# A change to a kernel

A Trainium2 kernel in raw Bass. Each change is traced through the code before it is run; then its result is given, and at the end why.

## The inputs

From the reference program:

~~~python
D_MODEL = 1024
BATCH = 1
SEQ = 1024
DEPTH = 1
MEM_LEN = 256
LN_EPS = 1e-5
DN_ALPHA = (2.0 * DEPTH) ** 0.25
DN_BETA = (8.0 * DEPTH) ** -0.25
DIL_GROUPS = ((128, 1), (512, 4), (2048, 16))
N_DIL_GROUPS = 3
DIL_HEADS = 4
DIL_HEAD_DIM = 128
DIL_WIDTH = DIL_HEADS * DIL_HEAD_DIM
DIL_GROUP_COLS = N_DIL_GROUPS * DIL_HEADS * DIL_HEAD_DIM
DIL_QKV_COLS = 3 * DIL_GROUP_COLS
DIL_BLOCK = 128
REL_BUCKETS = 32
REL_MAX_DIST = 2048
HG_HEADS = 4
HG_DK = 128
HG_DV = 128
HG_WIDTH = HG_HEADS * HG_DV
HG_COLS = 4 * HG_WIDTH
HG_I_OFF = DIL_QKV_COLS + HG_WIDTH
HG_CHUNK = 64
MEM_HEADS = 4
MEM_HEAD_DIM = 128
MEM_WIDTH = MEM_HEADS * MEM_HEAD_DIM
N_BRANCHES = 3
GATE_COLS = N_BRANCHES * D_MODEL
IN_COLS = DIL_QKV_COLS + HG_COLS + MEM_WIDTH + GATE_COLS
IN_SPLITS = (DIL_QKV_COLS, DIL_QKV_COLS + HG_COLS, DIL_QKV_COLS + HG_COLS + MEM_WIDTH)
PEER_HEADS = 8
PEER_N_KEYS = 128
PEER_N_EXPERTS = PEER_N_KEYS * PEER_N_KEYS
PEER_DHALF = 128
PEER_DKEY = 2 * PEER_DHALF
def setup_inputs(seed: int = 0) -> dict:
    key = jax.random.key(seed)
    ks = jax.random.split(key, 18)
    f32 = jnp.float32
    def nrm(k, shape, scale):
        return jax.random.normal(k, shape, f32) * scale
    col_scale = np.ones((IN_COLS,), np.float32)
    col_scale[2 * DIL_GROUP_COLS:3 * DIL_GROUP_COLS] = DN_BETA
    col_scale[HG_I_OFF:HG_I_OFF + HG_WIDTH] = DN_BETA
    mem_scale = np.concatenate([np.ones((MEM_WIDTH,)), np.full((MEM_WIDTH,), DN_BETA)]).astype(np.float32)
    d_inv = D_MODEL ** -0.5
    return {
        'x': nrm(ks[0], (BATCH, SEQ, D_MODEL), 1.0),
        'mem': nrm(ks[1], (BATCH, MEM_LEN, D_MODEL), 1.0),
        'w_in': nrm(ks[2], (DEPTH, D_MODEL, IN_COLS), d_inv) * jnp.asarray(col_scale),
        'b_gate': nrm(ks[3], (DEPTH, GATE_COLS), 0.1),
        'w_mem_kv': nrm(ks[4], (DEPTH, D_MODEL, 2 * MEM_WIDTH), d_inv) * jnp.asarray(mem_scale),
        'rel_bias': nrm(ks[5], (REL_BUCKETS, N_DIL_GROUPS * DIL_HEADS), 0.3),
        'hgrn_lb': nrm(ks[6], (DEPTH + 1, HG_HEADS * HG_DK), 0.1),
        'hgrn_norm_w': 1.0 + nrm(ks[7], (DEPTH, HG_WIDTH), 0.05),
        'w_branch': nrm(ks[8], (DEPTH, N_BRANCHES, DIL_WIDTH, D_MODEL), DIL_WIDTH ** -0.5 * DN_BETA),
        'w_out': nrm(ks[9], (DEPTH, D_MODEL, D_MODEL), d_inv * DN_BETA),
        'ln1_g': 1.0 + nrm(ks[10], (DEPTH, D_MODEL), 0.05),
        'ln1_b': nrm(ks[11], (DEPTH, D_MODEL), 0.02),
        'w_peer_q': nrm(ks[12], (DEPTH, D_MODEL, PEER_HEADS * PEER_DKEY), d_inv),
        'peer_sub_keys': nrm(ks[13], (DEPTH, PEER_HEADS, 2, PEER_N_KEYS, PEER_DHALF), PEER_DHALF ** -0.5),
        'peer_u': nrm(ks[14], (DEPTH, PEER_N_EXPERTS, D_MODEL), d_inv),
        'peer_v': nrm(ks[15], (DEPTH, PEER_N_EXPERTS, D_MODEL), DN_BETA),
        'ln2_g': 1.0 + nrm(ks[16], (DEPTH, D_MODEL), 0.05),
        'ln2_b': nrm(ks[17], (DEPTH, D_MODEL), 0.02),
    }
def setup_inputs(seed=0):
    import zlib
    import numpy as np
    out = dict(_drawn_inputs(seed))
    spreads = {}
    factors = {'b_gate': 3.343, 'rel_bias': 3.58, 'hgrn_norm_w': 3.003, 'ln2_b': 2.881}
    for name, (base, spread) in spreads.items():
        noise = np.random.default_rng([zlib.crc32(name.encode()), seed]).standard_normal(out[name].shape)
        drawn = base * np.exp(spread * noise) if base else spread * noise
        out[name] = __import__('jax').numpy.asarray(drawn.astype(out[name].dtype))
    for name, factor in factors.items():
        out[name] = (out[name] * factor).astype(out[name].dtype)
    return out
~~~

## The kernel

This version passes the check below. Parts that the changes do not touch are left out, as marked.

~~~python
import math
from contextlib import ExitStack
import numpy as np
import concourse.bass as bass
from concourse import mybir
F32 = mybir.dt.float32
F32R = mybir.dt.float32r
U32 = mybir.dt.uint32
ALU = mybir.AluOpType
ACT = mybir.ActivationFunctionType
AX = mybir.AxisListType.X
P = 128
S = 1024
D = 1024
KD = D // P
HALF = 512
NHALF = S // HALF
NB = HALF // P
NH = 4
# ... lines 20 to 37 left out
TOK = 4
# ... lines 39 to 47 left out
E_ROWS = 4
E_GROUPS = SLOTS // E_ROWS
E_MID, E_OUT, E_PQ = 8, 8, 8
G_OUT = E_MID * (D // P) // E_ROWS
G_PQ = G_OUT + E_OUT * (D // P // 2) // E_ROWS
C_Q, C_K, C_V = 0, G * NH * P, 2 * G * NH * P
C_HG = 3 * G * NH * P
C_MQ = C_HG + 4 * NH * P
C_GATE = C_MQ + NH * P
HEAD_TILES = [("f", C_HG), ("i", C_HG + 512), ("hq", C_HG + 1024), ("g", C_HG + 1536), ("mq", C_MQ)]
for _g in range(G):
# ... lines 59 to 64 stand in the diff
NT = T_PQ + 2 * PH
LATER = NT // 2 - T_MID // 2
def bucket_constants():
    exact = BUCKETS // 2
    onehot = np.zeros((BUCKETS, G, 384), np.float32)
    mask = np.zeros((NH, G, 384), np.float32)
    for g, dil in enumerate(DIL):
        for y in range(384):
            delta = (255 if g < 2 else 63) - y
# ... lines 74 to 94 left out
class Steps:
    def __init__(self, sem, names, seed=1):
        self.sem = sem
        self.seed = seed
        self.names = names
        self.n = len(names)
        self.at = {name: i + 1 for i, name in enumerate(names)}
        assert len(self.at) == self.n, "two steps of one name"
        self.emitted = 0
    def after(self, name, it):
        return (it + self.seed) * self.n + self.at[name]
    def mark(self, name):
        assert self.names[self.emitted % self.n] == name, (self.names[self.emitted % self.n], name)
        self.emitted += 1
        return self.sem, 1
# ... lines 110 to 114 left out
        self.before = {}
# ... lines 116 to 120 left out
P:q1 Tv1 p0p p0c lb0 P:k2 pmp pmc pvm qk1a qk1b P:v2 pv0 ms P:q2 Tv2 qk2a qk2b
p1p p1c lb1 pv1 p2p p2c lb2 pv2""".split()
JOBS = [n for n in PE_HEAD if ":" not in n]
DVE_HEAD = """fa key gm scan d1 inat qe ke d2 kl scm qa vt0 s0 s1 s2 s3 s4 s5 s6 s7 s8
l0x l0y l0b mx0 mxma mxmb nmm vt1 rl0 lse0 ho1 rlm c0c cmc l1a l1b mx1 vt2 rl1 lse1
hout l2a l2b mx2 c1c rl2 lse2 c2c
m1 m2 md e1 e2 ew ea1 ea2 eo""".split()
ACT_HEAD = """f i hq sg mq ln e1 e1n k0 e2 e3 kln q0 vn0 k1 x0_0 x0_1 x0_2 x0_3 ln0 xm_0 xm_1 xm_2 xm_3
pn0 sq q1 pnm vn1 vmh c0p lbc0 k2 cmp ovm x1_0 x1_1 x1_2 x1_3 ln1 ov0 pn1 rs rx q2 vn2 c1p lbc1
x2_0 x2_1 x2_2 x2_3 ln2 pn2 ov1 c2p lbc2 ov2 me er1 er2""".split()
TILE_EVAC = {"f": ("A", "f"), "i": ("A", "i"), "hq": ("A", "hq"), "g": ("V", "gm"), "mq": ("A", "mq")}
for _g in range(G):
    TILE_EVAC |= {f"k{_g}": ("A", f"k{_g}"), f"v{_g}": ("V", f"vt{_g}"), f"q{_g}": ("A", f"q{_g}")}
JOB_EVAC = {
    "Ti": ("V", "inat"), "sc": ("V", "scm"), "Tkl": ("A", "kln"), "u0": ("V", "s7"), "u1": ("V", "s8"),
    "Tv0": ("A", "vn0"), "Tv1": ("A", "vn1"), "Tv2": ("A", "vn2"),
    "qk0a": ("V", "l0y"), "qk0b": ("V", "l0b"), "qma": ("A", "xm_1"), "qmb": ("A", "xm_3"),
    "qk1a": ("V", "l1a"), "qk1b": ("V", "l1b"), "qk2a": ("V", "l2a"), "qk2b": ("V", "l2b"),
    "ho": ("V", "ho1"), "ms": ("A", "rs"), "pmp": ("A", "cmp"), "pmc": ("V", "cmc"), "pvm": ("A", "ovm"),
    "p0p": ("A", "c0p"), "p0c": ("V", "c0c"), "p1p": ("A", "c1p"), "p1c": ("V", "c1c"),
    "p2p": ("A", "c2p"), "p2c": ("V", "c2c"), "lb0": ("A", "lbc0"), "lb1": ("A", "lbc1"), "lb2": ("A", "lbc2"),
    "pv0": ("A", "ov0"), "pv1": ("A", "ov1"), "pv2": ("A", "ov2"),
}
def layer(nc, A):
    x_d, out_d = A["x"], A["out"]
    w_in = A["w_in"].rearrange("l (k p) c -> p (l k) c", p=P)
    w_br = A["w_branch"].rearrange("l b (k p) c -> p (l b) k c", p=P)
# ... lines 148 to 160 left out
    wh_d = dram("wh_d", (T_MID, P, KD, P))
    wl_d = dram("wl_d", (T_MID, P, KD, P))
    qp_d = dram("qp_d", (NHALF, 2 * PH, P, HALF))
    h1_d = dram("h1_d", (NHALF * NB, P, D))
# ... lines 165 to 167 left out
    with ctx:
        def sem(name):
            return ctx.enter_context(nc.semaphore(name))
# ... lines 171 to 199 left out
        x_hi = at("x_hi", [P, KD, HALF], F32R)
        x_lo = at("x_lo", [P, KD, HALF], F32R)
# ... lines 202 to 238 left out
        o_hi = at("o_hi", [P, 3 * NH, HALF], F32R, offset=r_head)
        o_lo = at("o_lo", [P, 3 * NH, HALF], F32R)
        m_hi = at("m_hi", [P, KD, HALF], F32R)
        m_lo = at("m_lo", [P, KD, HALF], F32R)
        sgate = at("sgate", [P, 3, HALF])
        assert top[0] <= r_side
        macc = at("macc", [P, 2, HALF], offset=r_br)
# ... lines 246 to 286 left out
        mem_n = at("mem_n", [P, 2, D])
        mem_t = at("mem_t", [P, KD, MEM])
        wkv = at("wkv", [P, KD, HALF])
        wvv = over("wvv", "x_hi", [P, KD, HALF])
        x_n = [at("x_n0", [P, NB, D], offset=r_side), at("x_n1", [P, NB, D], offset=r_top)]
        table = at("table", [P, ROWS, P], offset=r_c)
        u_ring = at("u_ring", [P, U_ROWS, D])
        score_in = at("score_in", [P, 2, 4, P])
        v_ring = at("v_ring", [P, V_TILES, D])
        h1 = at("h1", [P, D])
        res2 = at("res2", [P, D])
        g2 = at("g2", [P, D])
        b2 = at("b2", [P, D])
# ... lines 300 to 310 left out
        split_v = [[nc.alloc_sbuf_tensor_at(f"split_v{part}_{i}", [P, D], F32R, offset=where["u_ring"] + (2 * i + part) * D * 4)
                    for part in range(2)] for i in range(2)]
        split_c = [nc.alloc_sbuf_tensor_at(f"split_c{i}", [P, 2, 2, P], F32R, offset=where[f"hot1_{i}"]) for i in range(2)]
        def late_topk_tiles(free):
            def lay(name, buf, skip, shape, dt=F32):
                return nc.alloc_sbuf_tensor_at(name + "_own", list(shape), dt, offset=where[buf] + skip)
# ... lines 317 to 338 left out
        assert where["hot1_1"] == where["hot1_0"] + 2 * D and where["bmv2"] + 32 + 4 * SLOTS <= where["coefe"]
        tk_tiles.append(late_topk_tiles(where["bmv2"] + 32))
        ps = [ctx.enter_context(nc.psum_tensor(f"ps{i}", [P, HALF], F32)) for i in range(6)]
# ... lines 342 to 354 left out
        hi_in = [sem(f"hi_in{i}") for i in range(2)]
        lo_in = [sem(f"lo_in{i}") for i in range(2)]
        hi_used = [sem(f"hi_used{i}") for i in range(2)]
        xn_in = sem("xn_in")
        stage = sem("stage")
        waited = sem("waited")
        PE = Steps(sem("pe_head"), PE_HEAD)
        V = Steps(sem("dve_head"), DVE_HEAD)
        AC = Steps(sem("act_head"), ACT_HEAD)
# ... lines 364 to 370 stand in the diff
        OA = Steps(sem("out_act"), "c0 c1".split())
        OV = Steps(sem("out_dve"), "r0 r1".split())
        res_in = sem("res_in")
        LV = Steps(sem("ln_dve"), [f"st{tb}" for tb in range(NB)] + [f"ag{tb}" for tb in range(NB)] + ["ep", "rc"]
                   + [f"{n}{tb}" for n in ("nm", "sg", "sb") for tb in range(NB)])
        LA = Steps(sem("ln_act"), ["sq"])
        h1_out = sem("h1_out")
        XP = Steps(sem("xt_pe"), [f"t{k}" for k in range(KD)])
        XA = Steps(sem("xt_act"), [f"hi{k}" for k in range(KD)])
        XV = Steps(sem("xt_dve"), [f"lo{k}" for k in range(KD)])
        QP = Steps(sem("pq_pe"), "Q0 Q1".split())
        QA = Steps(sem("pq_act"), "c0 c1".split())
        TP = Steps(sem("topk_pe"), [f"s{q}" for q in range(4)])
        TA = Steps(sem("topk_act"), ["ex"])
        TK = Steps(sem("topk_dve"), [f"{n}{q}" for q in range(4) for n in
                   "max at rest max2 at2 indf cand cmax cat crest cmax2 cat2 pos1_ pos2_ posf eq in got idx gsub".split()]
                   + "gsum grec gate".split())
# ... lines 388 to 393 left out
        e_in = [sem(f"e_in{s}") for s in range(E_ROWS)]
# ... lines 395 to 412 left out
        FA = Steps(sem("fin_act"), ["sq"], seed=0)
        FV = Steps(sem("fin_dve"), "st ag ep rc nm sg sb".split(), seed=0)
# ... lines 415 to 454 left out
        def cross(eng, n):
            eng.drain().then_inc(stage, 1)
            eng.wait_ge(stage, 3 * n)
# ... lines 458 to 461 left out
        def boundary(hf, k):
            return 2 + 6 * hf + k
        @block.sync
        def _(sp):
# ... lines 466 to 486 left out
            rep = bass.AP(tensor=bias_rows.tensor, offset=0, ap=[[384, G * NH], [0, P], [1, 384]])
# ... lines 488 to 490 left out
            with nc.allow_non_contiguous_dma(reason="rows of a diagonal-constant block"):
                for g in range(2):
                    for h in range(NH):
                        src = bass.AP(tensor=bias_skew.tensor, offset=(g * NH + h) * P * 384 + P - 1, ap=[[383, P], [1, 2 * P]])
                        sp.dma_start(tab[:, g * NH + h, :], src).then_inc(setup_dma, 16)
                        n += 1
                for h in range(NH):
                    for u in range(4):
                        src = bass.AP(tensor=bias_skew.tensor, offset=(2 * NH + h) * P * 384 + 31, ap=[[383, 32], [32, 2], [1, 32]])
# ... lines 500 to 517 left out
            def weight(b, m, src, k=KD):
                sp.wait_ge(w_split[b], 2 * m + 2)
                apart(sp)
                sp.dma_start(w_raw[b][:, 0:k, :], src).then_inc(w_landed[b], 16)
# ... lines 522 to 529 left out
            def stored(n):
                return [t[bass.ds(n, 1)].rearrange("a p k c -> (a p) k c") for t in (wh_d, wl_d)]
# ... lines 532 to 537 left out
            def load_queries(hf, tb, q):
# ... lines 539 to 541 left out
                sp.dma_start(tk_tiles[hf].qs[q % 2][:, :, :],
                             qp_d[hf, 4 * q:4 * q + 4, :, bass.ds(P * tb, P)].rearrange("a p t -> p a t")).then_inc(qs_in[q % 2], 16)
# ... lines 544 to 548 left out
            def edges(hf, h, it, g):
                sp.wait_ge(PE.sem, PE.after(f"pv{g}", it - 1))
                apart(sp)
                sp.wait_ge(V.sem, V.after(("l0b", "l1b", "l2b")[g], it - 1))
                apart(sp)
                if g == 0:
                    sp.dma_start(bias[:, 0, :], bias_tabs[1, bass.ds(h, 1)].rearrange("a p k -> (a p) k")).then_inc(edge_in[g], 16)
                sp.dma_start(bias[:, g + 1, :], bias_tabs[hf, bass.ds(g * NH + h, 1)].rearrange("a p k -> (a p) k")).then_inc(edge_in[g], 16)
                if hf == 1:
                    c = HALF - P if g == 0 else 0
                    sp.dma_start(kp[g][:, :], kspill[g, bass.ds(h, 1), :, c:HALF].rearrange("a p k -> (a p) k")).then_inc(edge_in[g], 16)
                    sp.dma_start(vp[g][:, :], vspill[g, bass.ds(h, 1), :, c:HALF].rearrange("a p k -> (a p) k")).then_inc(edge_in[g], 16)
            def load_ln(hf):
                sp.wait_ge(stage, 3 * boundary(hf, 2))
                sp.dma_start(res[:, :, :], x_d[0, hf * HALF:(hf + 1) * HALF, :].rearrange("(b p) d -> p b d", p=P)).then_inc(res_in, 16)
# ... lines 564 to 574 stand in the diff
                        load_ln(hf)
                    for t in range(2):
                        weight(t, skip + T_OUT // 2 + e, w_out[:, :, 2 * P * e + P * t:2 * P * e + P * t + P])
                with sp.Fori(0, PH) as e:
                    for t in range(2):
                        weight(t, skip + T_PQ // 2 + e, w_pq[:, :, bass.ds(2 * P * e + P * t, P)])
            def first_half():
                sp.wait_ge(stage, 3 * (boundary(0, 0) - 1))
                for h in range(NH):
# ... lines 584 to 590 left out
                for n in (T_MID - 2, T_MID - 1):
                    save(n)
                with sp.Fori(0, KD) as j:
                    for t in range(NT_MID):
                        mid_weight(0, j, t)
                late_weights(0, 0)
            def second_half():
                sp.wait_ge(stage, 3 * (boundary(1, 0) - 1))
                for b in range(2):
                    sp.wait_ge(w_saved[b], 32 * (T_MID // 2) + 32)
                load_topk()
                with sp.Fori(0, NH) as h:
                    for t, (name, c0) in enumerate(HEAD_TILES):
                        if t in (0, 1, 4, 7):
                            load_queries(0, h, (0, 1, 4, 7).index(t))
# ... lines 606 to 617 stand in the diff
                        mid_weight(LATER, j, t)
                late_weights(1, LATER)
            for hf in range(NHALF):
                if hf == 0:
                    first_half()
                else:
                    second_half()
                sp.wait_ge(stage, 3 * boundary(hf, 3))
                sp.dma_start(h1_d[NB * hf:NB * hf + NB].rearrange("b p d -> p b d"), res[:, :, :]).then_inc(h1_out, 16)
# ... lines 627 to 629 left out
                else:
                    sp.wait_ge(stage, 3 * boundary(1, 4))
# ... lines 632 to 648 left out
            for p in range(NBLK + 1):
                for i in range(NTILE):
# ... lines 651 to 656 left out
                    if i == PICK_TILE + HALF_T and p + 3 < NBLK:
# ... lines 658 to 661 left out
                        if p == 1:
                            sp.dma_start(g2[:, :], A["ln2_g"].to_broadcast([P, D])).then_inc(par_in, 16)
                            sp.dma_start(b2[:, :], A["ln2_b"].to_broadcast([P, D])).then_inc(par_in, 16)
# ... lines 665 to 677 left out
        def _(pool):
# ... lines 679 to 682 left out
            def split_lo_only(b, m, k=KD):
                pool.wait_ge(w_split[b], 2 * m + 3)
                pool.tensor_tensor(out=w_lo[b][:, 0:k, :], in0=w_raw[b][:, 0:k, :], in1=w_hi[b][:, 0:k, :].bitcast(F32),
                                   op=ALU.subtract).then_inc(w_split[b], 1)
            def split_hi_lo(b, m):
# ... lines 688 to 693 left out
                split_lo_only(b, m)
            def u_rows(first, last, group, slot):
                for k in range(first, last):
                    s, r, g = k % E_ROWS, k // E_ROWS % 2, group + k // E_ROWS
                    pool.wait_ge(e_dots, E_ROWS * g + s + 1)
                    if s == 0:
                        pool.wait_ge(e_blk, 48)
                        pool.tensor_copy(icole[:, r, :], pidxe[:, bass.ds(slot + k, E_ROWS)]).then_inc(e_idx, 1)
                        pool.wait_ge(e_idx, g + 1)
                    apart(pool)
                    pool.indirect_dma_start(out=e_ring[:, s, :], out_offset=None, in_=u_tab,
                                            in_offset=bass.IndirectOffsetOnAxis(ap=icole[:, r, s:s + 1], axis=0)).then_inc(e_in[s], 16)
            with pool.Fori(0, NH) as h:
                for t in range(NT_HEAD):
                    split_hi_lo(t % 2, NT_HEAD // 2 * h + t // 2)
            for hf in range(NHALF):
# ... lines 710 to 716 stand in the diff
                    for t in range(2):
                        split_lo_only(t, t0 + T_OUT // 2 + e)
                        if hf == 1:
                            u_rows(E_OUT * t // 2, E_OUT * (t + 1) // 2, G_OUT + E_OUT // E_ROWS * e, E_ROWS * G_OUT + E_OUT * e)
                with pool.Fori(0, PH // 2) as e:
                    for t in range(4):
                        split_lo_only(t % 2, t0 + T_PQ // 2 + 2 * e + t // 2)
                        if hf == 1:
                            u_rows(E_PQ * t // 4, E_PQ * (t + 1) // 4, G_PQ + E_PQ // E_ROWS * e, E_ROWS * G_PQ + E_PQ * e)
            pool.wait_ge(stage, 3 * boundary(1, 4))
            for n in range(1, NBLK):
                pool.wait_ge(pk_in[n % 2], 32 * (n // 2) + 32)
                for k in range(SLOTS):
                    pool.wait_ge(u_dots, dots_before(n, k) + 1)
                    pool.indirect_dma_start(
                        out=u_ring[:, slot_of(n, k), :], out_offset=None, in_=u_tab,
                        in_offset=bass.IndirectOffsetOnAxis(ap=pidx[n % 2][:, k:k + 1], axis=0)).then_inc(u_in[slot_of(n, k)], 16)
        @block.tensor
        def _(pe):
            pe.sem_inc(PE.sem, PE.n)
            for st in (MP, OP, XP, QP, TP):
# ... lines 738 to 774 left out
            cross(pe, 1)
            def tile(n, hi, lo, k_n, out, ready=False):
                b, m = n
                if ready:
                    pe.wait_ge(hi_in[b], 16 * (m - NT // 2) + 16)
                else:
                    pe.wait_ge(w_split[b], 2 * (m - hf * (T_MID // 2)) + 3)
                for k in range(k_n):
                    first = pe.matmul(out, w_hi[b][:, k, :], hi[:, k, :], start=(k == 0), stop=False)
                    if k == 0:
                        first.then_inc(w_used[1 - b], 1)
                    pe.matmul(out, w_hi[b][:, k, :], lo[:, k, :], start=False, stop=False)
                if ready:
                    pe.wait_ge(lo_in[b], 16 * (m - NT // 2) + 16)
                else:
                    pe.wait_ge(w_split[b], 2 * (m - hf * (T_MID // 2)) + 4)
                for k in range(k_n):
                    last = pe.matmul(out, w_lo[b][:, k, :], hi[:, k, :], start=False, stop=(k == k_n - 1))
                    if ready and k == 0:
                        last.then_inc(hi_used[b], 1)
                return last
# ... lines 796 to 812 left out
            for hf in range(NHALF):
                t0 = hf * NT // 2
                pe.wait_ge(xn_in, 16 + 16 * hf)
                transposed_half(x_n[hf], 2 * hf)
                cross(pe, boundary(hf, 0))
                with pe.Fori(0, NH) as h:
                    it = NH * hf + h
                    def a(name):
                        pe.wait_ge(AC.sem, AC.after(name, it))
                    def v(name):
                        pe.wait_ge(V.sem, V.after(name, it))
# ... lines 824 to 914 left out
                    for j in range(2):
                        out = bank(f"qm{'ab'[j]}")
                        a("mq")
                        for n in range(2):
                            b = 2 * j + n
                            last = pe.matmul(out[:, MEM * n:MEM * n + MEM], qm_t[:, P * b:P * b + P],
                                             km[:, bass.ds(h, 1), :].rearrange("p a m -> p (a m)"), start=True, stop=True)
# ... lines 922 to 955 left out
                    logits(2, 0)
                    logits(2, 1)
                    a("pn1")
                    prob_t(0, "1", 0)
                    prob_t(0, "1", 1)
                    lse_rows(1)
                    values(1, 0)
                    a("pn2")
                    prob_t(1, "2", 0)
# ... lines 965 to 986 stand in the diff
                        last.then_inc(e_raised, 1)
                with pe.Fori(1, KD) as j:
                    for t in range(NT_MID):
                        gated(j, t)
                cross(pe, boundary(hf, 2))
                with pe.Fori(0, KD // 2) as e:
                    it = KD // 2 * hf + e
                    for t in range(2):
                        pe.wait_ge(OA.sem, OA.after(f"c{t}", it - 1))
                        tile((t, t0 + T_OUT // 2 + e), m_hi, m_lo, KD, ps[t][:, :]).then_inc(*OP.mark(f"O{t}"))
# ... lines 997 to 1002 left out
                cross(pe, boundary(hf, 3))
                with pe.Fori(0, PH // 2) as e2:
                    for e, t in ((2 * e2 + u, t) for u in range(2) for t in range(2)):
                        it = PH * hf + e
                        pe.wait_ge(QA.sem, QA.after(f"c{t}", it - 1))
                        tile((t, t0 + T_PQ // 2 + e), x_hi, x_lo, KD, ps[t][:, :]).then_inc(*QP.mark(f"Q{t}"))
                cross(pe, boundary(hf, 4))
                if hf == 0:
                    cross(pe, boundary(hf, 5))
# ... lines 1012 to 1099 left out
        def _(act):
            act.sem_inc(AC.sem, AC.n)
# ... lines 1102 to 1126 left out
            def split_hi(it):
                for k in range(KD):
                    act.wait_ge(XP.sem, XP.after(f"t{k}", it))
                    act.activation(x_hi[:, k, :], ps[2 + k % 4][:, :], ACT.Copy).then_inc(*XA.mark(f"hi{k}"))
            def weight_hi(b, m, k=KD):
                act.wait_ge(w_landed[b], 16 * (m - hf * (T_MID // 2)) + 16)
                act.wait_ge(w_used[b], m + 1)
                apart(act)
                act.wait_ge(w_saved[b], 32 * (T_MID // 2) + 32)
                act.activation(w_hi[b][:, 0:k, :], w_raw[b][:, 0:k, :], ACT.Copy).then_inc(w_split[b], 1)
# ... lines 1137 to 1139 left out
            def store_topk(hf, tb):
# ... lines 1141 to 1143 left out
                act.dma_start(idx_d[bass.ds(it, 1)].rearrange("a p k -> (a p) k"), tk_tiles[hf].idxu[:, :]).then_inc(tk_out, 16)
                act.dma_start(gate_d[bass.ds(it, 1)].rearrange("a p k -> (a p) k"), tk_tiles[hf].gout[:, :]).then_inc(tk_out, 16)
# ... lines 1146 to 1148 left out
            for hf in range(NHALF):
                t0 = hf * NT // 2
                split_hi(2 * hf)
                cross(act, boundary(hf, 0))
                with act.Fori(0, NH) as h:
# ... lines 1154 to 1156 left out
                    def v(name, back=0):
                        act.wait_ge(V.sem, V.after(name, it - back))
                    def me(name):
                        act.wait_ge(AC.sem, AC.after(name, it))
                    def copy(step, out, in_, func=ACT.Copy, **kw):
                        return act.activation(out, in_, func, **kw).then_inc(*AC.mark(step))
# ... lines 1163 to 1169 left out
                    def exps(g, i, source, tag):
                        for b in range(NB):
                            act.activation(prob[i][:, b, :], source(b), ACT.Exp, bias=stat[:, g, 0, b:b + 1],
                                           scale=(SCALE if tag == "m" else 1.0), accum_out=stat[:, g, 1, b:b + 1]).then_inc(*AC.mark(f"x{tag}_{b}"))
                    def normalise(g, tag, i):
# ... lines 1175 to 1177 left out
                        last.then_inc(*AC.mark("pn" + tag))
# ... lines 1179 to 1186 left out
                    def spill(g):
                        if hf == 0:
                            me(f"vn{g}")
                            act.dma_start(kspill[g, bass.ds(h, 1)].rearrange("a p k -> (a p) k"), k_t[:, g, :]).then_inc(spilled[g], 16)
                            act.dma_start(vspill[g, bass.ds(h, 1)].rearrange("a p k -> (a p) k"), v_n[:, g, :]).then_inc(spilled[g], 16)
# ... lines 1192 to 1197 left out
                    copy("f", hf_[:, :], pj(0), ACT.Sigmoid)
# ... lines 1199 to 1206 left out
                    copy("sg", hg[:, :], pj(3), ACT.Sigmoid)
# ... lines 1208 to 1253 left out
                    copy("vmh", vmh[:, :, :], vm[:, :, bass.ds(P * h, P)])
# ... lines 1255 to 1264 left out
                    copy("ovm", branch[:, bass.ds(2 * NH + h, 1), :].rearrange("p a t -> p (a t)"), job("pvm")[:, :])
# ... lines 1266 to 1276 left out
                    by_residue("q2", q_t, 2, 13, "P:q2")
# ... lines 1278 to 1294 left out
                    lse_out(2)
                    values_out(2)
                    v("md")
                    copy("me", lseb[:, :, :], lseb[:, :, :], ACT.Exp)
                    v("e2")
                    copy("er1", msum[:, :], msum[:, :], ACT.Ln)
                    me("er1")
                    copy("er2", msum[:, :], msum[:, :], ACT.Exp, scale=-1.0)
                    if hf == 1:
                        store_topk(0, h)
# ... lines 1305 to 1321 stand in the diff
                    for t in range(2):
                        weight_hi(t, t0 + T_OUT // 2 + e)
                    for t in range(2):
                        act.wait_ge(OP.sem, OP.after(f"O{t}", it))
                        act.wait_ge(OP.sem, OP.after(f"T{t}", it - 1))
                        act.activation(mixt[:, t, :], ps[t][:, :], ACT.Copy).then_inc(*OA.mark(f"c{t}"))
                act.wait_ge(LV.sem, LV.after("ep", hf))
                act.activation(bmv[:, :, 3:4], bmv[:, :, 2:3], ACT.Sqrt).then_inc(*LA.mark("sq"))
                split_hi(2 * hf + 1)
                cross(act, boundary(hf, 3))
                def query(e, t):
# ... lines 1333 to 1338 left out
                    act.dma_start(qp_d[hf, bass.ds(2 * e + t, 1)].rearrange("a p k -> (a p) k"), qst[t][:, :]).then_inc(qp_out[t], 16)
                weight_hi(0, t0 + T_PQ // 2)
                weight_hi(1, t0 + T_PQ // 2)
                query(0, 0)
                with act.Fori(1, PH) as e:
                    weight_hi(0, t0 + T_PQ // 2 + e)
                    query(e - 1, 1)
                    weight_hi(1, t0 + T_PQ // 2 + e)
# ... lines 1347 to 1350 left out
                cross(act, boundary(hf, 4))
                if hf == 0:
                    cross(act, boundary(hf, 5))
# ... lines 1354 to 1358 left out
            def scale(n, sub):
                t0 = TOK * sub
                act.wait_ge(hot_one, NSUB * n + sub + 1)
                for m in range(TOK):
                    last = act.activation(hot1[sub % 2][:, m, :], hot1[sub % 2][:, m, :], ACT.Copy, scale=by_slot[:, 2, t0 + m:t0 + m + 1])
                last.then_inc(hot_scaled, 1)
            def pair_out(n, sub):
                t0, r0 = TOK * sub, first_row(n)
# ... lines 1367 to 1372 left out
                last = act.activation(table[:, r0:r0 + near, t0:t0 + TOK].rearrange("p i t -> p t i"), src[:, :, 0:near], ACT.Copy)
                if near < P:
                    last = act.activation(table[:, 0:P - near, t0:t0 + TOK].rearrange("p i t -> p t i"), src[:, :, near:P], ACT.Copy)
# ... lines 1376 to 1431 left out
        def _(dve):
            dve.sem_inc(V.sem, V.n)
# ... lines 1434 to 1437 left out
            dve.sem_inc(e_dots, E_ROWS)
# ... lines 1439 to 1456 left out
            dve.tensor_tensor(out=lbc[:, 24:28], in0=lbc[:, 8:12], in1=lbc[:, 20:24], op=ALU.mult).then_inc(setup_dve, 1)
            dve.tensor_tensor(out=lbc[:, 28:32], in0=lbc[:, 12:16], in1=lbc[:, 20:24], op=ALU.mult).then_inc(setup_dve, 1)
# ... lines 1459 to 1469 left out
            def norm(mark, step, it, rows, stats, mv, gain, shift, sqrt_done):
# ... lines 1471 to 1481 left out
                dve.tensor_scalar(out=rows, in0=rows, scalar1=mv[:, 0:1], scalar2=mv[:, 3:4], op0=ALU.subtract, op1=ALU.mult).then_inc(*mark("nm"))
                dve.wait_ge(step.sem, step.after("nm", it))
                dve.tensor_tensor(out=rows, in0=rows, in1=gain, op=ALU.mult).then_inc(*mark("sg"))
                dve.wait_ge(step.sem, step.after("sg", it))
                dve.tensor_tensor(out=rows, in0=rows, in1=shift, op=ALU.add).then_inc(*mark("sb"))
            def topk(hf, tb, q, part, bank):
# ... lines 1488 to 1493 left out
                def mark(name):
                    return TK.mark(f"{name}{q}")
# ... lines 1496 to 1547 left out
                else:
# ... lines 1549 to 1559 left out
                    dve.tensor_tensor(out=pk, in0=pk, in1=tk.indf[:, :, :].unsqueeze(2).to_broadcast([P, 4, TOPK, TOPK]),
                                      op=ALU.mult).then_inc(*mark("in"))
# ... lines 1562 to 1566 left out
                    dve.scalar_tensor_tensor(out=tk.idxu[:, 2 * TOPK * q:2 * TOPK * (q + 1)].rearrange("p (h k) -> p h k", h=2),
                                             in0=tk.got[:, :, 0, :], scalar=float(P), in1=tk.got[:, :, 1, :],
                                             op0=ALU.mult, op1=ALU.add).then_inc(*mark("idx"))
                    dve.tensor_tensor(out=tk.gex[:, heads, :], in0=tk.best[:, mine, :],
                                      in1=tk.best[:, mine, 0:1].to_broadcast([P, 2, TOPK]), op=ALU.subtract).then_inc(*mark("gsub"))
            def topk_gates(hf, tb):
# ... lines 1573 to 1578 left out
                dve.tensor_tensor(out=tk.gout[:, :].rearrange("p (h k) -> p h k", h=PH), in0=tk.gex[:, :, :],
                                  in1=tk.gsm[:, 1, :].unsqueeze(2).to_broadcast([P, PH, TOPK]), op=ALU.mult).then_inc(*TK.mark("gate"))
            def e_rows(first, last, group, slot):
                for k in range(first, last):
# ... lines 1583 to 1587 left out
                    dve.tensor_tensor_reduce(out=e_ring[:, s, :], in0=e_ring[:, s, :], in1=h1_up[:, :, :].rearrange("p c n -> p (c n)"), scale=1.0, scalar=0.0,
                                             op0=ALU.mult, op1=ALU.add, accum_out=dotse[:, r, s:s + 1]).then_inc(e_dots, 1)
                    if s == E_ROWS - 1:
                        dve.wait_ge(e_dots, E_ROWS * g + 2 * E_ROWS)
                        dve.tensor_copy(coefe[:, bass.ds(slot + k - s, E_ROWS)], dotse[:, r, :]).then_inc(e_moved, 1)
            def e_gates():
                dve.wait_ge(e_gelu, 1)
                dve.tensor_tensor(out=coefe[:, :], in0=coefe[:, :], in1=pgatee[:, :], op=ALU.mult).then_inc(u_coef, 1)
            for hf in range(NHALF):
# ... lines 1597 to 1607 left out
                with dve.Fori(0, NH) as h:
                    it = NH * hf + h
                    def a(name, back=0):
                        dve.wait_ge(AC.sem, AC.after(name, it - back))
                    def p(name, back=0):
                        dve.wait_ge(PE.sem, PE.after(name, it - back))
                    def me(name):
                        dve.wait_ge(V.sem, V.after(name, it))
                    def job(name):
                        return ps[banks.bank[name]]
                    def tt(step, out, in0, in1, op):
                        dve.tensor_tensor(out=out, in0=in0, in1=in1, op=op).then_inc(*V.mark(step))
# ... lines 1620 to 1625 left out
                    def logit(step, g, blocks, src, table):
                        dve.scalar_tensor_tensor(out=prob[1 if g == 2 else 0][:, blocks, :],
                                                 in0=src, scalar=SCALE, in1=table, op0=ALU.mult, op1=ALU.add).then_inc(*V.mark(step))
                    def softmax_scale(g, tag):
                        a(f"x{tag}_3")
                        dve.reciprocal(stat[:, g, 2, :], stat[:, g, 1, :]).then_inc(*V.mark("rl" + tag))
# ... lines 1632 to 1634 left out
                    def maxes(g, i, last):
                        me(last)
                        dve.tensor_reduce(out=stat[:, g, 0, :], in_=prob[i][:, :, :], axis=AX, op=ALU.max, negate=True).then_inc(*V.mark(f"mx{g}"))
                    def v_tokens(g, t):
                        p(f"P:v{g}")
                        p(f"Tv{g - 1}") if g else p(f"Tv{G - 1}", 1)
                        dve.tensor_copy(grouped(v_tmp[:, :], DIL[g]), psum_by_residue(ps[PJ[t % len(PJ)]][:, :], DIL[g])).then_inc(*V.mark(f"vt{g}"))
# ... lines 1642 to 1647 left out
                    dve.tensor_scalar(out=hf_[:, :], in0=hf_[:, :], scalar1=lbc[:, head_col(28)], scalar2=lbc[:, head_col(24)],
                                      op0=ALU.mult, op1=ALU.add).then_inc(*V.mark("fa"))
# ... lines 1650 to 1652 left out
                    dve.tensor_scalar(out=hkey[:, :], in0=hf_[:, :], scalar1=-1.0, scalar2=1.0, op0=ALU.mult, op1=ALU.add).then_inc(*V.mark("key"))
# ... lines 1654 to 1659 left out
                    dve.tensor_tensor_scan(out=ha[:, :], data0=resets[:, :], data1=hlf[:, :], initial=0.0, op0=ALU.mult, op1=ALU.add).then_inc(*V.mark("scan"))
# ... lines 1661 to 1664 left out
                    dve.tensor_copy(inat[:, :, :].rearrange("p b d -> p (b d)"), job("Ti")[:, :]).then_inc(*V.mark("inat"))
# ... lines 1666 to 1674 left out
                    dve.copy_predicated(scm[:, :], causal[:, :], job("sc")[:, :]).then_inc(*V.mark("scm"))
# ... lines 1676 to 1678 left out
                    tt("qa", hq[:, :], hq[:, :], he3[:, :], ALU.mult)
                    v_tokens(0, 6)
                    beside(6)
                    dve.tensor_copy(chain[:, 0, :], state[:, head_col(0), :].rearrange("p a d -> p (a d)")).then_inc(*V.mark("s0"))
                    for c in range(NCH):
# ... lines 1684 to 1687 left out
                        dve.scalar_tensor_tensor(out=out, in0=chain[:, c, :], scalar=he3[:, CH * c + CH - 1:CH * c + CH],
                                                 in1=job(f"u{c % 2}")[:, P * (c // 2):P * (c // 2) + P], op0=ALU.mult, op1=ALU.add).then_inc(*V.mark(f"s{c + 1}"))
# ... lines 1690 to 1699 left out
                    for j in range(2):
                        p(f"qm{'ab'[j]}")
                        dve.tensor_reduce(out=stat[:, 3, 3, 2 * j:2 * j + 2], in_=pairs(f"qm{'ab'[j]}"), axis=AX, op=ALU.max).then_inc(*V.mark(f"mxm{'ab'[j]}"))
                    me("mxmb")
                    dve.tensor_scalar(out=stat[:, 3, 0, :], in0=stat[:, 3, 3, :], scalar1=-SCALE, scalar2=None, op0=ALU.mult).then_inc(*V.mark("nmm"))
# ... lines 1705 to 1710 left out
                    dve.scalar_tensor_tensor(out=ht[:, :], in0=job("ho")[:, :], scalar=cols[:, head_col(32)], in1=hg[:, :],
                                             op0=ALU.mult, op1=ALU.mult).then_inc(*V.mark("ho1"))
# ... lines 1713 to 1722 left out
                    dve.tensor_copy(ptc[1][:, :], job("p0c")[:, :]).then_inc(*V.mark("c0c"))
# ... lines 1724 to 1726 left out
                    dve.tensor_copy(ptc[0][:, :], job("pmc")[:, :]).then_inc(*V.mark("cmc"))
# ... lines 1728 to 1734 left out
                    tt("hout", branch[:, head_col(NH), :].rearrange("p a t -> p (a t)"), ht[:, :], hrs[:, :], ALU.mult)
# ... lines 1736 to 1738 left out
                    dve.tensor_copy(ptc[0][:, :], job("p1c")[:, :]).then_inc(*V.mark("c1c"))
# ... lines 1740 to 1743 left out
                    dve.tensor_copy(ptc[1][:, :], job("p2c")[:, :]).then_inc(*V.mark("c2c"))
# ... lines 1745 to 1756 left out
                    tt("ew", og[:, :, :], og[:, :, :], lseb[:, :, :], ALU.mult)
# ... lines 1758 to 1763 left out
                    tt("eo", branch[:, head_col(0), :].rearrange("p a t -> p (a t)"), og[:, 0, :], msum[:, :], ALU.mult)
                cross(dve, boundary(hf, 1))
                for b in range(3):
                    part = slice(NH * b, NH * b + NH)
                    dve.tensor_copy(o_hi[:, part, :], branch[:, part, :]).then_inc(o_split, 1)
                    dve.wait_ge(o_split, 6 * hf + 2 * b + 1)
                    dve.tensor_tensor(out=o_lo[:, part, :], in0=branch[:, part, :], in1=o_hi[:, part, :].bitcast(F32), op=ALU.subtract).then_inc(o_split, 1)
                dve.wait_ge(o_split, 6 * hf + 6)
                apart(dve)
                with dve.Fori(0, KD) as j:
                    it = KD * hf + j
                    def m(name):
                        dve.wait_ge(MV.sem, MV.after(name, it))
                    for b in range(3):
                        if hf == 1:
                            e_rows(2 * b, 2 * b + 2, E_MID // E_ROWS * j, E_MID * j)
                        dve.wait_ge(MA.sem, MA.after(f"s{b}", it))
# ... lines 1781 to 1787 stand in the diff
                            m(f"a{b}")
                    if hf == 1:
                        e_rows(6, 8, E_MID // E_ROWS * j, E_MID * j)
                    mh = m_hi[:, bass.ds(j, 1), :].rearrange("p a t -> p (a t)")
                    ml = m_lo[:, bass.ds(j, 1), :].rearrange("p a t -> p (a t)")
                    dve.tensor_copy(mh, macc[:, 0, :]).then_inc(*MV.mark("hi"))
                    m("hi")
                    dve.tensor_tensor(out=ml, in0=macc[:, 0, :], in1=mh.bitcast(F32), op=ALU.subtract).then_inc(*MV.mark("lo"))
                cross(dve, boundary(hf, 2))
                dve.wait_ge(res_in, 48 * (hf + 1))
                with dve.Fori(0, KD // 2) as e:
                    it = KD // 2 * hf + e
                    for t in range(2):
                        if hf == 1:
                            e_rows(4 * t, 4 * t + 4, G_OUT + E_OUT // E_ROWS * e, E_ROWS * G_OUT + E_OUT * e)
                        dve.wait_ge(OP.sem, OP.after(f"T{t}", it))
                        r = res[:, :, bass.ds(2 * P * e + P * t, P)]
                        dve.scalar_tensor_tensor(out=r, in0=r, scalar=ALPHA, in1=ps[2 + t][:, :].rearrange("p (b c) -> p b c", b=NB),
                                                 op0=ALU.mult, op1=ALU.add).then_inc(*OV.mark(f"r{t}"))
# ... lines 1807 to 1819 left out
                for tb in range(NB):
                    dve.wait_ge(LV.sem, LV.after("rc", hf))
                    dve.tensor_scalar(out=res[:, tb, :], in0=res[:, tb, :], scalar1=bmv[:, tb, 0:1], scalar2=bmv[:, tb, 3:4],
                                      op0=ALU.subtract, op1=ALU.mult).then_inc(*LV.mark(f"nm{tb}"))
                for tb in range(NB):
                    dve.wait_ge(LV.sem, LV.after(f"nm{tb}", hf))
                    dve.tensor_tensor(out=res[:, tb, :], in0=res[:, tb, :], in1=ln_g[:, :], op=ALU.mult).then_inc(*LV.mark(f"sg{tb}"))
# ... lines 1827 to 1830 left out
                cross(dve, boundary(hf, 3))
                if hf == 1:
                    with dve.Fori(0, PH // 2) as e:
                        e_rows(0, E_PQ, G_PQ + E_PQ // E_ROWS * e, E_ROWS * G_PQ + E_PQ * e)
                    e_gates()
                cross(dve, boundary(hf, 4))
                if hf == 0:
                    cross(dve, boundary(hf, 5))
# ... lines 1839 to 1847 left out
            def hots(n, sub):
                t0 = TOK * sub
                def of(a):
                    return by_slot[:, a, t0:t0 + TOK].unsqueeze(2).to_broadcast([P, TOK, P])
# ... lines 1852 to 1861 left out
            def dot(n, k):
# ... lines 1863 to 1865 left out
                dve.tensor_tensor_reduce(out=u_ring[:, slot_of(n, k), :], in0=u_ring[:, slot_of(n, k), :], in1=h1_up[:, :, :].rearrange("p c n -> p (c n)"),
                                         scale=1.0, scalar=0.0, op0=ALU.mult, op1=ALU.add, accum_out=coef[:, k:k + 1]).then_inc(u_dots, 1)
            def coefficients(n):
                dve.wait_ge(u_gelu, n)
                dve.tensor_tensor(out=coef[:, :], in0=coef[:, :], in1=pgate[n % 2][:, :], op=ALU.mult).then_inc(u_coef, 1)
            def add_rows(n):
                dve.wait_ge(closed, n + 1)
                dve.wait_ge(res2_in, 16 * n + 16)
                for c in range(2):
                    r = res2[:, HALF * c:HALF * c + HALF]
                    last = dve.scalar_tensor_tensor(out=r, in0=r, scalar=ALPHA, in1=ps[2 * (n % 2) + c][:, :], op0=ALU.mult, op1=ALU.add)
                last.then_inc(summed, 1)
            def finish(n, part):
# ... lines 1879 to 1888 left out
                elif part == 2:
# ... lines 1890 to 1892 left out
                    dve.tensor_scalar(out=res2[:, :], in0=res2[:, :], scalar1=bmv2[:, 0:1], scalar2=bmv2[:, 3:4],
                                      op0=ALU.subtract, op1=ALU.mult).then_inc(*FV.mark("nm"))
                elif part == 3:
                    dve.wait_ge(par_in, 32)
                    dve.wait_ge(FV.sem, FV.after("nm", n))
                    dve.tensor_tensor(out=res2[:, :], in0=res2[:, :], in1=g2[:, :], op=ALU.mult).then_inc(*FV.mark("sg"))
# ... lines 1899 to 1957 left out
~~~

## The check

Each version is built for the chip and then run in the instruction-level simulator with its race detector on. The run must end, and the outputs must be finite and agree with the reference within bounds. A version can fail by a data race, a semaphore race, a deadlock, NaN or inf, wrong values, a read of memory that it has not written, or a refusal by the build. The simulator fills memory that was never written with NaN and refuses most reads of bytes that still belong to an earlier tile.

## Change 1, to the kernel above

~~~diff
--- before.py
+++ after.py
@@ -59,6 +59,7 @@
     HEAD_TILES += [(f"k{_g}", C_K + 512 * _g), (f"v{_g}", C_V + 512 * _g), (f"q{_g}", C_Q + 512 * _g)]
 NT_HEAD = len(HEAD_TILES)
 NT_MID = 6
+MID_K = [D // P] * 3 + [4] * 3
 T_MID = NH * NT_HEAD
 T_OUT = T_MID + KD * NT_MID
 T_PQ = T_OUT + KD
@@ -364,7 +365,7 @@
         BY = {"A": AC, "V": V}
         edge_in = [sem(f"edge_in{g}") for g in range(G)]
         spilled = [sem(f"spilled{g}") for g in range(G)]
-        MP = Steps(sem("mid_pe"), "G0 B0 G1 B1 G2 B2".split())
+        MP = Steps(sem("mid_pe"), "G0 G1 G2 B0 B1 B2".split())
         MA = Steps(sem("mid_act"), "s0 s1 s2".split())
         MV = Steps(sem("mid_dve"), "g0 g1 a1 g2 a2 hi lo".split())
         OP = Steps(sem("out_pe"), "O0 O1 T0 T1".split())
@@ -564,11 +565,11 @@
                 sp.dma_start(ln_g[:, :], A["ln1_g"].to_broadcast([P, D])).then_inc(res_in, 16)
                 sp.dma_start(ln_b[:, :], A["ln1_b"].to_broadcast([P, D])).then_inc(res_in, 16)
             def mid_weight(skip, j, t):
-                b, m = t // 2, T_MID // 2 + NT_MID // 2 * j + t // 2
-                if t % 2 == 0:
+                b, m = t % 3, T_MID // 2 + NT_MID // 2 * j + t // 2
+                if t < 3:
                     weight(t % 2, skip + m, w_in[:, :, bass.ds(C_GATE + b * D + P * j, P)])
                 else:
-                    weight(t % 2, skip + m, w_br[:, b, :, bass.ds(P * j, P)], NH)
+                    weight(t % 2, skip + m, w_br[:, b, :, bass.ds(P * j, P)], MID_K[t])
             def late_weights(hf, skip):
                 for e in range(KD // 2):
                     if e == 1:
@@ -606,12 +607,12 @@
                         if name[0] == "k":
                             edges(1, h, NH + h, int(name[1]))
                         ready(t % 2, NT_HEAD // 2 * h + t // 2, stored(NT_HEAD * h + t))
-                for t in range(2):
+                for t in range(3):
                     mid_weight(LATER, 0, t)
                 sp.wait_ge(tk_out, 32 * NB + 32)
                 sp.wait_ge(stage, 3 * boundary(1, 1))
                 load_e_block()
-                for t in range(2, NT_MID):
+                for t in range(3, NT_MID):
                     mid_weight(LATER, 0, t)
                 with sp.Fori(1, KD) as j:
                     for t in range(NT_MID):
@@ -710,7 +711,7 @@
                 t0 = LATER * hf
                 with pool.Fori(0, KD) as j:
                     for t in range(NT_MID):
-                        split_lo_only(t % 2, t0 + T_MID // 2 + NT_MID // 2 * j + t // 2, KD if t % 2 == 0 else NH)
+                        split_lo_only(t % 2, t0 + T_MID // 2 + NT_MID // 2 * j + t // 2, MID_K[t])
                         if hf == 1:
                             u_rows(E_MID * t // NT_MID, E_MID * (t + 1) // NT_MID, E_MID // E_ROWS * j, E_MID * j)
                 with pool.Fori(0, KD // 2) as e:
@@ -965,22 +966,26 @@
                     prob_t(1, "2", 1)
                     lse_rows(2)
                     values(2, 1)
-                cross(pe, boundary(hf, 1))
                 def gated(j, t):
                     it = KD * hf + j
-                    b, name = t // 2, f"{'GB'[t % 2]}{t // 2}"
+                    b = t % 3
                     n = (t % 2, t0 + T_MID // 2 + NT_MID // 2 * j + t // 2)
-                    if t % 2 == 0:
-                        pe.wait_ge(MA.sem, MA.after(f"s{(b - 1) % 3}", it - (b == 0)))
-                        last = tile(n, x_hi, x_lo, KD, ps[0][:, :])
+                    if t < 3:
+                        pe.wait_ge(MA.sem, MA.after(f"s{b}", it - 1))
+                        last = tile(n, x_hi, x_lo, KD, ps[b][:, :])
                     else:
-                        pe.wait_ge(MV.sem, MV.after(f"g{(b - 1) % 3}", it - (b == 0)))
+                        pe.wait_ge(MV.sem, MV.after(f"g{b}", it - 1))
                         pe.wait_ge(o_split, 6 * hf + 2 * b + 2)
-                        last = tile(n, o_hi[:, NH * b:NH * b + NH, :], o_lo[:, NH * b:NH * b + NH, :], NH, ps[1][:, :])
-                    last.then_inc(*MP.mark(name))
-                for t in range(NT_MID):
+                        last = tile(n, o_hi[:, NH * b:NH * b + NH, :], o_lo[:, NH * b:NH * b + NH, :], NH, ps[3 + b][:, :])
+                    last.then_inc(*MP.mark(f"{'GB'[t // 3]}{b}"))
+                pe.wait_ge(V.sem, V.after("vt2", NH * hf + NH - 1))
+                gated(0, 0)
+                pe.wait_ge(AC.sem, AC.after("q2", NH * hf + NH - 1))
+                gated(0, 1)
+                cross(pe, boundary(hf, 1))
+                for t in range(2, NT_MID):
                     gated(0, t)
-                    if hf == 1 and t == 0:
+                    if hf == 1 and t == 2:
                         pe.wait_ge(e_blk, 48)
                         for c in range(2):
                             last = pe.matmul(h1_up[:, c, :], ident[:, :], h1e[:, HALF * c:HALF * c + HALF], start=True, stop=True)
@@ -1305,17 +1310,24 @@
                 if hf == 0:
                     for g in range(G):
                         act.wait_ge(spilled[g], 32 * NH + 32)
-                cross(act, boundary(hf, 1))
-                with act.Fori(0, KD) as j:
+                def mid_hi(j, t):
+                    weight_hi(t % 2, t0 + T_MID // 2 + NT_MID // 2 * j + t // 2, MID_K[t])
+                def mid_gates(j):
                     it = KD * hf + j
                     for b in range(3):
-                        n = t0 + T_MID // 2 + NT_MID // 2 * j + b
-                        weight_hi(0, n)
-                        weight_hi(1, n, NH)
                         act.wait_ge(MP.sem, MP.after(f"G{b}", it))
                         act.wait_ge(MV.sem, MV.after(f"g{b}", it - 1))
-                        act.activation(sgate[:, b, :], ps[0][:, :], ACT.Sigmoid,
+                        act.activation(sgate[:, b, :], ps[b][:, :], ACT.Sigmoid,
                                        bias=cols[:, bass.ds(KD * b + j, 1)]).then_inc(*MA.mark(f"s{b}"))
+                        mid_hi(j, 3 + b)
+                for t in range(3):
+                    mid_hi(0, t)
+                cross(act, boundary(hf, 1))
+                mid_gates(0)
+                with act.Fori(1, KD) as j:
+                    for t in range(3):
+                        mid_hi(j, t)
+                    mid_gates(j)
                 cross(act, boundary(hf, 2))
                 with act.Fori(0, KD // 2) as e:
                     it = KD // 2 * hf + e
@@ -1781,7 +1793,7 @@
                         dve.wait_ge(MP.sem, MP.after(f"B{b}", it))
                         if b == 0:
                             dve.wait_ge(MV.sem, MV.after("lo", it - 1))
-                        dve.tensor_tensor(out=macc[:, min(b, 1), :], in0=ps[1][:, :], in1=sgate[:, b, :], op=ALU.mult).then_inc(*MV.mark(f"g{b}"))
+                        dve.tensor_tensor(out=macc[:, min(b, 1), :], in0=ps[3 + b][:, :], in1=sgate[:, b, :], op=ALU.mult).then_inc(*MV.mark(f"g{b}"))
                         if b:
                             m(f"g{b}")
                             dve.tensor_tensor(out=macc[:, 0, :], in0=macc[:, 0, :], in1=macc[:, 1, :], op=ALU.add).then_inc(*MV.mark(f"a{b}"))
~~~

### Trace

1. The diff in order.
 - `MID_K` = [8,8,8,4,4,4], the k count of mid tile t.
 - `MP` names become G0 G1 G2 B0 B1 B2.
 - `mid_weight`: branch b = t % 3. Gate weights go to t 0..2 and branch weights to t 3..5. Buffer t % 2 and index m stay.
 - SP second half: three mid weights, not two, come before `wait_ge(stage, 3 * boundary(1, 1))` and `load_e_block()`.
 - Pool: `split_lo_only` takes its k from `MID_K[t]`.
 - PE: `gated` writes ps[b] and ps[3 + b]. `gated(0, 0)` and `gated(0, 1)` move ahead of `cross(pe, boundary(hf, 1))`. The h1_up matmuls move after t == 2.
 - ACT: `mid_hi` for t 0..2 moves ahead of the cross. `mid_gates` reads ps[b] and issues `mid_hi(j, 3 + b)`.
 - DVE: reads ps[3 + b].

2. Are k counts and shapes consistent? For t = 0..2, SP loads 8 blocks, ACT rounds 8, Pool subtracts 8 and PE runs KD = 8. For t = 3..5 each uses 4, and PE passes NH = 4. b = t % 3 gives 0,1,2 for both groups, matching `C_GATE + b * D` and `w_br[:, b]`. Marks run G0 G1 G2 B0 B1 B2 against the new `MP` list. This closes.

3. Do the early tiles overwrite live banks? `v_tokens` reads `ps[PJ[t % len(PJ)]]`. With 14 head tiles, v2 is t = 12 and q2 is t = 13. The definition of `PJ` is left out. PE waits for `vt2` of the last head before writing ps[0] and for `q2` before ps[1], which fits v2 in ps[0] and q2 in ps[1]. x_hi and x_lo are rewritten only in the later `split_hi(2 * hf + 1)`. Nothing printed contradicts this.

4. Steady bank reuse: G{b} waits for `s{b}` of it - 1, the last reader of ps[b]. B{b} waits for `g{b}` of it - 1, the last reader of ps[3 + b]. `sgate[:, b]` is rewritten after `g{b}` of it - 1. At it = 0 each wait is for at most n, the seeded value. This closes.

5. Why two tiles before the cross? The first matmul of a tile on buffer b increments `w_used[1 - b]`, and `weight_hi` waits for `w_used[b]` >= m + 1. Tiles alternate 0,1,0,1, so rounding into buffer 1 at index m needs tile (0, m) started, and rounding into buffer 0 at m + 1 needs tile (1, m) started. The seeding is in left-out lines, but this is the alternation that the counts describe. ACT before its cross does t = 0, t = 1 (needs G0 started) and t = 2 (needs G1 started). PE runs G0 and G1 before its cross, so ACT and PE agree on that point.

6. Steady ACT order: after s0, `mid_hi(j, 3)` needs G2 started, whose hi was rounded already. `mid_hi(j, 4)` needs B0 started and `mid_hi(j, 5)` needs B1 started. The next trip's t = 0 needs B2 started. Each of those tiles has its hi part by then. No cycle between ACT and PE.

7. What does G1 need from Pool? `tile` with ready False waits for `w_split[b]` >= 2(m') + 3, then, before the lo matmuls, 2(m') + 4, with m' = m - hf·T_MID/2. Each tile adds one from `weight_hi` and one from `split_lo_only`, which itself waits for 2m' + 3. So the value 2m' + 4 on w_split[1] comes only from Pool's `split_lo_only` for t = 1.

8. First half, hf = 0: Pool runs `split_lo_only` for t = 0, then t = 1, with no `u_rows` between them. SP reaches mid_weight after the last saves with no boundary(0,1) wait in the printed lines. ACT's hi and Pool's lo both arrive, G0 and G1 finish, and all three engines cross. This half goes through.

9. Second half, hf = 1: Pool's loop body at j = 0, t = 0 runs `split_lo_only(0, ...)`, then `u_rows(E_MID * t // NT_MID, E_MID * (t + 1) // NT_MID, ...)` = u_rows(8·0//6, 8·1//6) = u_rows(0, 1). That is one row: k = 0, s = 0, g = 0. Its first wait, e_dots >= 1, is met by `dve.sem_inc(e_dots, E_ROWS)` = 4. Then, as s == 0, `pool.wait_ge(e_blk, 48)`.

10. Who raises e_blk to 48? The body of `load_e_block` is left out. Its name, and the PE wait on `e_blk` before it reads `h1e`, make it the loader. Its call stands on SP after `sp.wait_ge(stage, 3 * boundary(1, 1))`. boundary(1,1) = 2 + 6 + 1 = 9, so stage must reach 27. `cross` adds one per engine over PE, ACT and DVE, so 27 needs PE's own increment for boundary 9.

11. Can PE give that increment? PE's order is now `gated(0, 0)`, `gated(0, 1)`, `cross(pe, boundary(1, 1))`. `gated(0, 0)` finishes: Pool makes lo of t = 0 before u_rows. `gated(0, 1)` issues its hi matmuls, then waits for w_split[1] at 2m' + 4. Pool gives that only after `u_rows(0, 1)` for t = 0.

12. The cycle: PE in `gated(0, 1)` waits for Pool's lo of t = 1. Pool is stopped in `wait_ge(e_blk, 48)`. SP is stopped on stage >= 27 before `load_e_block`. Stage stands at most at 26, since PE has not crossed. Could another lo producer break it? `split_hi_lo` belongs to Pool's first-half head loop, and in the second half the head takes stored weights, so none is printed. Could e_blk hold 48 from before? The block is loaded once for the second half, and no other loader is printed.

13. Did the old order have it? There PE crossed before any mid tile, so stage reached 27 without Pool, e_blk followed, and Pool went on. The SP move to three weights does not help: raw data for t = 1 is present, yet its lo split is queued behind the gather on Pool. The Trainium skill describes engines as separate instruction streams joined only by semaphores, so Pool cannot take the t = 1 split ahead of its wait.

14. Weighing: the banks, marks and k counts close as far as printed. The four-way wait PE, Pool, SP, stage is met on every schedule at the start of the second half's mid phase, and no earlier fault was found in the first half. The main reservation is the left-out `load_e_block` body. The forecast is that the run stops there without finishing.

Verdict before the run: it deadlocks (chance of passing: 4 in 100).

### Result

The version deadlocked.

~~~text
DeadlockException: Deadlock detected!
simulate(): machine quiescent with 27 timeline(s) still parked — deadlock:
  core 0 I-1080: parked on SemWait { wait: SyncWait { sync_type: semaphore, id: 123, ant_name: Some("stage"), wait_mode: sem_ge_imm, wait_value: Some(27), wait_reg: None }, receive_overhead_ns: 0 }
  core 0 I-15937: parked on SemWait { wait: SyncWait { sync_type: semaphore, id: 123, ant_name: Some("stage"), wait_mode: sem_ge_imm, wait_value: Some(27), wait_reg: None }, receive_overhead_ns: 4 }
  core 0 I-19891: parked on SemWait { wait: SyncWait { sync_type: semaphore, id: 123, ant_name: Some("stage"), wait_mode: sem_ge_imm, wait_value: Some(27), wait_reg: None }, receive_overhead_ns: 7 }
  core 0 I-24459: parked on SemWait { wait: SyncWait { sync_type: semaphore, id: 160, ant_name: Some("e_blk"), wait_mode: sem_ge_imm, wait_value: Some(48), wait_reg: None }, receive_overhead_ns: 8 }
  core 0 I-9116: parked on SemWait { wait: SyncWait { sync_type: semaphore, id: 111, ant_name: Some("w_split1"), wait_mode: sem_ge_imm, wait_value: Some(132), wait_reg: None }, receive_overhead_ns: 29 }
[cut]
~~~

## Trying a fix

Steps 9 to 12 found it: 132 on `w_split1` is 2·64 + 4, PE's wait for Pool's t = 1 part; 48 is Pool's `e_blk` wait; 27 is boundary(1, 1). A repair must let Pool's t = 1 split precede its first gather. The message is cut.

~~~diff
--- before.py
+++ after.py
@@ -714,5 +714,5 @@
                         split_lo_only(t % 2, t0 + T_MID // 2 + NT_MID // 2 * j + t // 2, MID_K[t])
                         if hf == 1:
-                            u_rows(E_MID * t // NT_MID, E_MID * (t + 1) // NT_MID, E_MID // E_ROWS * j, E_MID * j)
+                            u_rows(E_MID * t // NT_MID if t > 1 else 0, E_MID * (t + 1) // NT_MID if t else 0, E_MID // E_ROWS * j, E_MID * j)
                 with pool.Fori(0, KD // 2) as e:
                     for t in range(2):
~~~

Pool now gathers no row after t = 0 and rows 0 and 1 after t = 1, so its t = 1 split comes before its wait for `e_blk`, and PE can finish `gated(0, 1)` and cross. All eight rows keep their order and ring slots; on later trips the waits name dots that DVE makes without any later split. What remains is the choice of early PSUM banks, which rests on left-out lines and which the deadlock may have hidden. Chance of passing: 85 in 100.

The patched version passed the check.

The run confirms that the deadlock is gone and that no second fault shows in the simulator; the patched version was not run on a chip. It is a cure, and both early tiles stay ahead of the cross. Given up: on each second-half trip, row 0's gather no longer precedes the t = 1 split. In the cause, "27 is boundary(1, 1)" is false: boundary(1, 1) is 9, and 27 is 3·9. "A repair must" is too strict: PE crossing between `gated(0, 0)` and `gated(0, 1)`, with ACT's `mid_hi(0, 2)` moved behind its own cross, would break this cycle too, at the price of one early tile. The claim about later trips rests partly on left-out lines of `e_rows`; the pass supports it.

## Why change 1 failed

The rule comes from the code and the message: no increment may stand behind a wait that depends on it. Before the change PE crossed ahead of the second half's mid tiles, so its increment of `stage` needed no Pool split of those tiles. A chip would be harmed too (not run), since the Trainium skill's overview gives each engine its own stream, joined only by semaphores, and its page on hangs lists unsatisfiable waits.

The trace in hindsight. The forecast was right. Steps 9 to 12 decided it. The message shows the three waits of the cycle; which engine is parked on each, and what would end it, come from the code.

The 26 of step 12 fits ACT and DVE having made their increments without PE.

Step 10 rested on the left-out body of `load_e_block`; the parked `e_blk` wait supports its reading. Step 3 is wrong in one detail that did not decide: the printed `split_hi` writes only `x_hi`, while the `lo` steps of `XV` place the writing of `x_lo` on DVE, in left-out lines. Step 3 rested on the left-out `PJ`, and step 5 on left-out seeding of `w_used`. The patched version passes with those lines unchanged, which speaks for both in the simulator.

To carry over. When work is moved ahead of a cross-engine barrier, follow each wait in it to the engine that satisfies it, and check that nothing earlier on that engine's queue, here a gather, waits, directly or through other engines, for something that comes only after the barrier.
